# A change to a kernel

A Trainium2 kernel in Tile. Each change is traced through the code before it is run; then its result is given, and at the end why.

## The inputs

From the reference program:

~~~python
D_MODEL = 1024
BATCH = 1
SEQ = 1024
DEPTH = 1
CHUNK = 64
N_PAST_CHUNKS = 8
BAND = (N_PAST_CHUNKS + 1) * CHUNK
ATT_HEADS = 8
ATT_HEAD_DIM = 64
ATT_WIDTH = ATT_HEADS * ATT_HEAD_DIM
MAX_REL = 256
N_REL = 2 * MAX_REL + 1
DN_HEADS = 4
DN_HEAD_DIM = 128
DN_WIDTH = DN_HEADS * DN_HEAD_DIM
CONV_K = 4
D_FF = 4 * D_MODEL
EPS = 1e-6
SPLITS = [ATT_WIDTH, 2 * ATT_WIDTH, 3 * ATT_WIDTH,
          3 * ATT_WIDTH + 3 * DN_WIDTH,
          3 * ATT_WIDTH + 4 * DN_WIDTH,
          3 * ATT_WIDTH + 4 * DN_WIDTH + DN_HEADS]
IN_COLS = 3 * ATT_WIDTH + 4 * DN_WIDTH + 2 * DN_HEADS
kernel_name = "hymba_chunkattn_gdn_hybrid"
_drawn_inputs = setup_inputs
def setup_inputs(seed: int = 0) -> dict:
    key = jax.random.key(seed)
    ks = jax.random.split(key, 16)
    f32 = jnp.float32
    def nrm(k, shape, s):
        return jax.random.normal(k, shape, f32) * s
    x = nrm(ks[0], (BATCH, SEQ, D_MODEL), 1.0)
    mix_norm_gain = 1.0 + nrm(ks[1], (DEPTH, D_MODEL), 0.05)
    w_in = nrm(ks[2], (DEPTH, D_MODEL, IN_COLS), D_MODEL ** -0.5)
    att_q_gain = 1.0 + nrm(ks[3], (DEPTH, ATT_HEAD_DIM), 0.05)
    att_k_gain = 1.0 + nrm(ks[4], (DEPTH, ATT_HEAD_DIM), 0.05)
    rel_bias = nrm(ks[5], (DEPTH, ATT_HEADS, N_REL), 0.2)
    att_out_gain = 1.0 + nrm(ks[6], (DEPTH, ATT_WIDTH), 0.05)
    dn_conv_w = nrm(ks[7], (DEPTH, CONV_K, 3 * DN_WIDTH), CONV_K ** -0.5)
    dn_a_log = jnp.log(jax.random.uniform(ks[8], (DEPTH, DN_HEADS), f32, 1.0, 16.0))
    dt = jnp.exp(jax.random.uniform(ks[9], (DEPTH, DN_HEADS), f32,
                                    float(np.log(1e-3)), float(np.log(1e-1))))
    dn_dt_bias = dt + jnp.log(-jnp.expm1(-dt))
    dn_out_gain = 1.0 + nrm(ks[10], (DEPTH, DN_HEAD_DIM), 0.05)
    w_out = nrm(ks[11], (DEPTH, D_MODEL, D_MODEL), D_MODEL ** -0.5)
    ffn_norm_gain = 1.0 + nrm(ks[12], (DEPTH, D_MODEL), 0.05)
    w_ff1 = nrm(ks[13], (DEPTH, D_MODEL, D_FF), D_MODEL ** -0.5)
    w_ff2 = nrm(ks[14], (DEPTH, D_FF, D_MODEL), D_FF ** -0.5)
    return {"x": x, "mix_norm_gain": mix_norm_gain, "w_in": w_in,
            "att_q_gain": att_q_gain, "att_k_gain": att_k_gain, "rel_bias": rel_bias,
            "att_out_gain": att_out_gain, "dn_conv_w": dn_conv_w, "dn_a_log": dn_a_log,
            "dn_dt_bias": dn_dt_bias, "dn_out_gain": dn_out_gain, "w_out": w_out,
            "ffn_norm_gain": ffn_norm_gain, "w_ff1": w_ff1, "w_ff2": w_ff2}
def setup_inputs(seed=0):
    import zlib
    import numpy as np
    out = dict(_drawn_inputs(seed))
    spreads = {}
    factors = {'dn_out_gain': 2.783, 'att_k_gain': 2.688}
    for name, (base, spread) in spreads.items():
        noise = np.random.default_rng([zlib.crc32(name.encode()), seed]).standard_normal(out[name].shape)
        drawn = base * np.exp(spread * noise) if base else spread * noise
        out[name] = __import__('jax').numpy.asarray(drawn.astype(out[name].dtype))
    for name, factor in factors.items():
        out[name] = (out[name] * factor).astype(out[name].dtype)
    return out
~~~

## The kernel

This version passes the check below. Parts that the changes do not touch are left out, as marked.

~~~python
from contextlib import ExitStack
import concourse.bass as bass
import concourse.tile as tile
from concourse import bass_utils, mybir
from concourse.masks import make_identity
from concourse._compat import with_exitstack
F32 = mybir.dt.float32
F32R = mybir.dt.float32r
AF = mybir.ActivationFunctionType
ALU = mybir.AluOpType
AX = mybir.AxisListType
P = 128
SEQ = 1024
DM = 1024
NKT = DM // P
NT = SEQ // P
TH = 512
TPH = TH // P
ATT_H = 8
ATT_D = 64
MAX_REL = 256
DN_H = 4
CONV_K = 4
DFF = 4 * DM
FB = 512
EPS = 1e-6
NEG = -1.0e30
AQ, AK, AV = 0, 512, 1024
DQ, DK, DV = 1536, 2048, 2560
DG, DAB = 3072, 3584
WIN = 640
N_W = 10
ORDER = "OSMOSMFSOMOSMSL"
LATE = 2
EARLY = 5
RS = "a"
NV = 6
WV = 2.5
@with_exitstack
def hymba_kernel(
    ctx: ExitStack,
    tc: tile.TileContext,
    x: bass.AP,
    x_t: bass.AP,
    mix_gain: bass.AP,
    w_in: bass.AP,
    q_gain: bass.AP,
    k_gain: bass.AP,
    bias_win: bass.AP,
    att_gain: bass.AP,
    conv_w: bass.AP,
    a_log: bass.AP,
    dt_bias: bass.AP,
    dn_gain: bass.AP,
    w_out: bass.AP,
    ffn_gain: bass.AP,
    w_ff1: bass.AP,
    w_ff2: bass.AP,
    out: bass.AP,
):
    nc = tc.nc
    PS = bass.MemoryType.PSUM
    cpool = ctx.enter_context(tc.tile_pool(name="cpool", bufs=1))
    spool = ctx.enter_context(tc.tile_pool(name="spool", bufs=12))
    dram = ctx.enter_context(tc.tile_pool(name="dram", bufs=1, space=bass.MemoryType.DRAM))
    quarters = ctx.enter_context(tc.tile_pool(name="quarters", bufs=6))
    mixer = ctx.enter_context(ExitStack())
    slots = {"x": 2, "jq": 2, "jv": 2, "jg": 2, "raw": 2, "cv": 5, "pp": 7, "dk": 8, "wr": 3, "on": 2, "wh": N_W,
             "u": 24, "wl": N_W}
    pools = {tag: mixer.enter_context(tc.tile_pool(name="pool_" + tag, bufs=n)) for tag, n in slots.items()}
    mpool = mixer.enter_context(tc.tile_pool(name="mpool", bufs=1))
    ps_a = mixer.enter_context(tc.tile_pool(name="ps_a", bufs=3, space=PS))
    ps_t = mixer.enter_context(tc.tile_pool(name="ps_t", bufs=2, space=PS))
    ps_o = mixer.enter_context(tc.tile_pool(name="ps_o", bufs=1, space=PS))
    ps_d = mixer.enter_context(tc.tile_pool(name="ps_d", bufs=2, space=PS))
    def page(tag, name, dt=F32, w=512):
        return pools[tag].tile([P, w], dt, tag=tag, name=name, bufs=slots[tag])
    def quarter(name, dt=F32):
        return quarters.tile([P, 4 * 512], dt, tag="m", name=name, bufs=6)
    def q4(t):
        return t.rearrange("p (k c) -> p k c", k=4)
    def part(t, i):
        return t[:, i * 512:(i + 1) * 512]
    def small(st, name, n):
        return spool.tile([P, 16 if st == "t" else 8], F32, tag="sm" + st, name=name)[:, 0:n]
    def bank(pool, name):
        return pool.tile([P, 512], F32, tag="bk", name=name)
    def b4(ap):
        return ap.rearrange("p (a b) -> p a b", a=4)
    ident = cpool.tile([P, P], F32, name="ident")
    make_identity(nc, ident)
    tri_u = mpool.tile([P, P], F32, name="tri_u")
    tri_s = mpool.tile([P, P], F32, name="tri_s")
    ones = cpool.tile([P, P], F32, name="ones")
    nc.gpsimd.memset(ones, 1.0)
    for t, pat, cm, base in ((tri_u, 1, -1, 0), (tri_s, -1, 1, -1)):
        nc.gpsimd.affine_select(
            out=t, in_=ones, pattern=[[pat, P]], compare_op=ALU.is_ge,
            fill=0.0, base=base, channel_multiplier=cm,
        )
    tri_ur = mpool.tile([P, P], F32R, name="tri_ur")
    tri_sr = mpool.tile([P, P], F32R, name="tri_sr")
    nc.vector.tensor_copy(tri_ur, tri_u)
    nc.vector.tensor_copy(tri_sr, tri_s)
    mhalf = cpool.tile([P, 16], F32, name="mhalf")
    nc.gpsimd.memset(mhalf, -0.5)
    def rsqrt(st, ss, n, scale, eps, name, out=None):
        eng = nc.vector if st in RS else nc.gpsimd
        v = small(st, name + "_v", n)
        eng.tensor_scalar(v, ss, scale, eps, ALU.mult, ALU.add)
        y = small(st, name + "_y", n)
        nc.gpsimd.tensor_tensor(y, v, mhalf[:, 0:n], ALU.pow)
        t = small(st, name + "_t", n)
        r = small(st, name + "_r", n) if out is None else out
        eng.tensor_tensor(t, y, y, ALU.mult)
        if st in RS:
            nc.vector.scalar_tensor_tensor(t, t, -0.5, v, ALU.mult, ALU.mult)
            nc.vector.scalar_tensor_tensor(r, t, 1.5, y, ALU.add, ALU.mult)
            return r
        nc.gpsimd.tensor_tensor(t, t, v, ALU.mult)
        nc.gpsimd.tensor_scalar(t, t, -0.5, 1.5, ALU.mult, ALU.add)
        nc.gpsimd.tensor_tensor(r, y, t, ALU.mult)
        return r
    def split(src, hi, lo, hi_eng, lo_eng):
        if hi_eng is nc.scalar:
            nc.scalar.copy(hi, src)
        else:
            hi_eng.tensor_copy(hi, src)
        lo_eng.tensor_tensor(lo, src, hi.bitcast(F32), ALU.subtract)
    lo_turn = [0]
    def load_w(src, name, tags=("wh", "wl")):
        raw = page("wr", name + "_r")
        nc.sync.dma_start(out=raw, in_=src)
        hi = page(tags[0], name + "_h", F32R)
        lo = page(tags[1], name + "_l", F32R)
        lo_turn[0] += 1
        split(raw, hi, lo, nc.scalar, nc.gpsimd if lo_turn[0] % 2 else nc.vector)
        return hi, lo
    def mm3(ps, terms):
        n = 3 * len(terms)
        i = 0
        for (ah, al), (bh, bl) in terms:
            for a, b in ((ah, bh), (ah, bl), (al, bh)):
                nc.tensor.matmul(ps, a, b, start=(i == 0), stop=(i == n - 1))
                i += 1
    mgain = cpool.tile([P, NKT], F32, name="mgain")
    r_col = cpool.tile([P, NT], F32, name="r_col")
    r_row, w_dk, squares = [None, None], [], [[None, None], [None, None]]
    u_low = [quarter(f"ul1_{i}", F32R) for i in range(2)]
    u = [[(page("u", f"uh{hf}_{k}", F32R), part(u_low[k // 4], k % 4) if hf else page("u", f"ul{hf}_{k}", F32R))
          for k in range(NKT)] for hf in range(2)]
    def load_xt(hf, k):
        raw = page("dk", f"xt{hf}{k}")
        nc.sync.dma_start(out=raw, in_=x_t[k, :, hf * TH:(hf + 1) * TH])
        if not hf and not k:
            nc.sync.dma_start(out=mgain, in_=mix_gain)
        hi, lo = u[hf][k]
        nc.scalar.mul(hi, raw, mgain[:, k:k + 1])
        nc.vector.scalar_tensor_tensor(lo, raw, mgain[:, k:k + 1], hi.bitcast(F32), ALU.mult, ALU.subtract)
        acc = squares[hf][k % 2]
        if acc is None:
            squares[hf][k % 2] = acc = page("pp", f"xs{hf}{k}")
            nc.scalar.activation(acc, raw, AF.Square)
        else:
            nc.scalar.activation(raw, raw, AF.Square)
            (nc.gpsimd if k % 2 else nc.vector).tensor_tensor(acc, acc, raw, ALU.add)
    for k in range(NKT):
        w_dk.append(load_w(w_in[k * P:(k + 1) * P, DK:DK + 512], f"wdk_{k}"))
        load_xt(0, k)
    def row_load(src, w, name):
        t = mpool.tile([P, w], F32, name=name)
        nc.sync.dma_start(out=t, in_=src.partition_broadcast(P))
        return t
    fgain = cpool.tile([P, NKT], F32, name="fgain")
    nc.sync.dma_start(out=fgain, in_=ffn_gain)
    gqk = mpool.tile([P, 3], F32, name="gqk")
    for i, src in enumerate((q_gain, k_gain)):
        for r0 in (0, 64):
            nc.sync.dma_start(out=gqk[r0:r0 + 64, i:i + 1], in_=src)
    nc.vector.scalar_tensor_tensor(gqk[:, 2:3], gqk[:, 0:1], ATT_D ** -0.5, gqk[:, 1:2], ALU.mult, ALU.mult)
    again = mpool.tile([P, 4], F32, name="again")
    nc.sync.dma_start(out=again, in_=att_gain)
    dtb = row_load(dt_bias, DN_H, "dtb")
    nea = row_load(a_log, DN_H, "nea")
    nc.scalar.activation(nea, nea, AF.Exp)
    nc.vector.tensor_scalar(nea, nea, -1.0, None, ALU.mult)
    cw = mpool.tile([P, 12, CONV_K], F32, name="cw")
    nc.sync.dma_start(out=cw, in_=conv_w)
    nc.vector.tensor_scalar(cw, cw, 0.5, None, ALU.mult)
    dng = mpool.tile([P, 1], F32, name="dng")
    nc.sync.dma_start(out=dng, in_=dn_gain)
    wab = mpool.tile([P, NKT, 8], F32, name="wab")
    nc.sync.dma_start(out=wab, in_=w_in[:, DAB:DAB + 8].rearrange("(k p) c -> p k c", p=P))
    wab2 = mpool.tile([P, NKT, 16], F32R, name="wab2")
    split(wab, wab2[:, :, 0:8], wab2[:, :, 8:16], nc.scalar, nc.vector)
    state = [mpool.tile([P, 4, P], F32, name=f"state{i}") for i in range(2)]
    nc.gpsimd.memset(state[0], 0.0)
    q_dr = dram.tile([NT, 64, 2, 2, 512], F32, name="q_dr")
    k_dr = dram.tile([4, 2, P, SEQ], F32, name="k_dr")
    v_dr = dram.tile([NT, P, 512], F32, name="v_dr")
    dq_dr = dram.tile([NT, P, 4, P], F32, name="dq_dr")
    dv_dr = dram.tile([NT, P, 4, P], F32, name="dv_dr")
    dg_dr = dram.tile([NT, P, 4, P], F32, name="dg_dr")
    a_dr = dram.tile([NT, P, 512], F32, name="a_dr")
    x_dr = dram.tile([NT * 4, 32, 4, 32], F32, name="x_dr")
    y_dr = dram.tile([NT * 4, 32, 4, 32], F32, name="y_dr")
    kt_dr = dram.tile([NT, P, 512], F32, name="kt_dr")
    h_dr = dram.tile([2, 2, P, 4, TH], F32, name="h_dr")
    f_dr = dram.tile([DFF // P, P, SEQ], F32, name="f_dr")
    mix = [[None, None], [None, None]]
    def row_scales(squares, hf, name, col, row):
        ps = bank(ps_t, f"{name}col{hf}")
        for q in range(TPH):
            for i, acc in enumerate(squares):
                nc.tensor.matmul(ps[:, q:q + 1], acc[:, q * P:(q + 1) * P], ones[:, 0:1], start=(i == 0),
                                 stop=(i == len(squares) - 1))
        rsqrt("a", ps[:, 0:TPH], TPH, 1.0 / DM, EPS, f"{name}{hf}", col)
        ps = bank(ps_t, f"{name}row{hf}")
        for q in range(TPH):
            nc.tensor.matmul(ps[:, q * P:(q + 1) * P], col[:, q:q + 1].broadcast_to([P, P]), ident,
                             start=True, stop=True)
        nc.scalar.copy(row, ps)
    def interleave(*gens, until=None):
        done = [0.0] * len(gens)
        live = set(range(len(gens)))
        while live:
            i = min(live, key=lambda k: done[k])
            g, w = gens[i]
            try:
                done[i] += next(g) / w
            except StopIteration:
                live.discard(i)
                if i == until:
                    return
    def load_block(col, name):
        return [load_w(w_in[k * P:(k + 1) * P, col:col + 512], f"{name}_{k}") for k in range(NKT)]
    def proj_T(u, w, ct, name):
        ps = bank(ps_a, name)
        s = slice(ct * P, (ct + 1) * P)
        mm3(ps, [((w[k][0][:, s], w[k][1][:, s]), u[k]) for k in range(NKT)])
        return ps
    def proj_N(u, w, t, name):
        ps = bank(ps_a, name)
        s = slice(t * P, (t + 1) * P)
        mm3(ps, [((u[k][0][:, s], u[k][1][:, s]), w[k]) for k in range(NKT)])
        return ps
    def silu2(y, dst, name):
        th = page("cv", name + "_th")
        nc.scalar.activation(th, y, AF.Tanh)
        nc.vector.scalar_tensor_tensor(dst, th, 1.0, y, ALU.add, ALU.mult)
    def spill(dst, hf, ct, src):
        nc.sync.dma_start(out=dst[4 * hf:4 * hf + 4, :, ct, :].rearrange("c p t -> p c t"), in_=b4(src))
    def first_proj(hf, pools):
        ps = [bank(p, f"dk{hf}{ct}_ps") for ct, p in enumerate(pools)]
        for k in range(NKT):
            (ah, al), (bh, bl) = w_dk[k], u[hf][k]
            for ct in range(len(ps)):
                s = slice(ct * P, (ct + 1) * P)
                for m, (a, b) in enumerate(((ah, bh), (ah, bl), (al, bh))):
                    nc.tensor.matmul(ps[ct], a[:, s], b, start=(k + m == 0), stop=(k == NKT - 1 and m == 2))
        return ps
    def delta_proj(u, col, base, name, dst, res=None, w=None, first=None):
        w = w or load_block(col, f"w{name}")
        tl = mpool.tile([P, 4, 3], F32, name=f"tl{name}")
# ... lines 265 to 296 left out
    def gate_proj(u):
        w = load_block(DG, "wg")
        for hf in range(2):
            for ct in range(4):
                n = f"g{hf}{ct}"
                ps = proj_T(u[hf], w, ct, n + "_ps")
                y = page("cv", n + "_y")
                nc.vector.scalar_tensor_tensor(y, ps, 0.5, r_row[hf], ALU.mult, ALU.mult)
                silu2(y, y, n)
                spill(dg_dr, hf, ct, y)
                yield 5200
    def ab_proj(u):
# ... lines 309 to 320 left out
        def s3(ap):
            return ap.rearrange("p (t c) -> p t c", c=4)
        lo, hi, a, b, m, g, e = (mpool.tile([P, 32], F32, name=f"ab_{k}") for k in ("lo", "hi", "a", "b", "m", "g", "e"))
# ... lines 324 to 335 left out
        beta = mpool.tile([P, 32], F32, name="beta")
# ... lines 337 to 342 left out
        edec = mpool.tile([P, 3, 32], F32, name="edec")
        nc.scalar.activation(edec.rearrange("p a b -> p (a b)"), dps[:, 0:96], AF.Exp)
        br, br2, nbr, ned = (mpool.tile([P, 32], F32, name=k) for k in ("br", "br2", "nbr", "ned"))
        nc.vector.tensor_scalar(ned, edec[:, 0, :], -1.0, None, ALU.mult)
        gh = mpool.tile([P, 32], F32R, name="gh")
        gl = mpool.tile([P, 32], F32, name="gl")
# ... lines 349 to 351 left out
    mark = mpool.tile([P, 1], F32, name="mark")
    def att_proj(u, col, kind):
        w = load_block(col, f"wa{kind}")
        for t in range(NT):
            n = f"a{kind}{t}"
            ps = proj_N(u[t // TPH], w, t % TPH, n + "_ps")
            if kind == "v":
                vs = page("raw", n + "_s", w=516)[:, 0:512]
                nc.scalar.mul(vs, ps, r_col[:, t:t + 1])
                nc.sync.dma_start(out=v_dr[t], in_=vs)
                if t == NV - 1:
                    nc.gpsimd.tensor_copy(mark, vs[:, 0:1])
                yield 5200
# ... lines 365 to 379 left out
            hi = page("on", n + "_h", F32R)
            lo = page("dk", n + "_l", F32R)
            if kind == "q":
                nc.scalar.mul(hi, tp, gqk[:, 2:3])
# ... lines 384 to 399 left out
    def bc_mask(m):
        return m.unsqueeze(1).broadcast_to([P, 4, P])
    def bc_row(s):
        return s.unsqueeze(2).broadcast_to([P, 4, P])
    def four(ps, lhs, rhs):
        for h in range(4):
            hs = slice(h * P, (h + 1) * P)
            nc.tensor.matmul(ps[:, hs], lhs(h, hs), rhs(h, hs), start=True, stop=True)
    def four_t(ps, src):
        for h in range(4):
            nc.tensor.transpose(ps[:, h * P:(h + 1) * P], src(h), ident)
    def head(t):
        return lambda h: t[:, h * P:(h + 1) * P]
    def decay(tag, n, ab, h4, msk, lhs, eng):
        g1 = page(tag, n + "g1", F32R)
        g2 = page(tag, n + "g2", F32R)
        eng.tensor_tensor(b4(g1), bc_mask(msk), bc_row(ab["gh"][:, h4]), ALU.mult)
        nc.gpsimd.tensor_tensor(b4(g2), bc_mask(msk), bc_row(ab["gl"][:, h4]), ALU.mult)
        dp = bank(ps_d, n + "d")
        nc.tensor.matmul(dp, lhs, g1, start=True, stop=False)
        nc.tensor.matmul(dp, lhs, g2, start=False, stop=True)
        L = page(tag, n)
        nc.scalar.activation(L, dp, AF.Exp)
        return L
    last_delta = [None]
    def sumsq(sq, st, tp, n):
        last_delta[0] = nc.scalar.activation(sq, tp, AF.Square).ins
        ss = small(st, n + "_ss", 4)
        nc.vector.tensor_reduce(ss, b4(sq), AX.X, ALU.add)
        return ss
    def delta_prep(kT, ab):
        for c in range(NT):
# ... lines 432 to 440 left out
            L = decay("pp", n + "_L", ab, h4, tri_s, tri_ur, nc.vector)
# ... lines 442 to 449 left out
            A = page("pp", n + "_A")
# ... lines 451 to 483 left out
    def delta_merge(c, res):
        n = f"m{c}"
        Ap, Yp, s1 = (page("pp", n + k) for k in ("_ab", "_yb", "_s1"))
        A, Y = b4(Ap), b4(Yp)
        X = s1[:, 384:512].rearrange("p (h e) -> p h e", h=4)
# ... lines 489 to 493 left out
        for b in range(4):
            bs = slice(32 * b, 32 * b + 32)
            nc.gpsimd.tensor_copy(Y[bs, :, bs], Yc[bs])
        yield 0
        p1 = bank(ps_d, n + "_p1")
        for c0 in (0, 64):
            for h in range(4):
                nc.tensor.matmul(p1[c0:c0 + 32, 32 * h:32 * h + 32], A[c0:c0 + 64, h, c0:c0 + 32],
                                 Y[c0:c0 + 64, h, c0 + 32:c0 + 64], start=True, stop=True)
            nc.scalar.copy(s1[c0:c0 + 32, 0:128], p1[c0:c0 + 32, 0:128])
        yield 500
        p2 = bank(ps_d, n + "_p2")
        for c0 in (0, 64):
            cs = slice(c0, c0 + 32)
            for h in range(4):
                hs = slice(32 * h, 32 * h + 32)
                nc.tensor.matmul(p2[cs, hs], X[cs, h, :], s1[cs, hs], start=True, stop=True)
            nc.scalar.mul(Y[cs, :, c0 + 32:c0 + 64], p2[cs, 0:128].rearrange("p (h e) -> p h e", h=4), -1.0)
        yield 500
        tp = bank(ps_d, n + "_tp")
        for h in range(4):
            nc.tensor.transpose(tp[0:64, h * 64:h * 64 + 64], Y[0:64, h, 0:64], ident[0:64, 0:64])
        for h in range(4):
            nc.tensor.matmul(tp[0:64, 256 + h * 64:320 + h * 64], A[64:128, h, 0:64], Y[64:128, h, 64:128],
                             start=True, stop=True)
        x1 = s1
        nc.scalar.copy(x1[0:64, :], tp[0:64, :])
        yield 700
        p4 = bank(ps_d, n + "_p4")
        for h in range(4):
            hs = slice(h * 64, h * 64 + 64)
            nc.tensor.matmul(p4[0:64, hs], x1[0:64, hs], x1[0:64, 256 + h * 64:320 + h * 64],
                             start=True, stop=True)
        nc.scalar.mul(Y[0:64, :, 64:128], p4[0:64, 0:256].rearrange("p (h e) -> p h e", h=4), -1.0)
        res[c] = Yp
        yield 400
    def delta_state(c, ab, kTs, Ys, D):
        n = f"c{c}"
        T = "dk" if c < EARLY else "wh" if c + 1 < NT else "jv"
        h4 = slice(4 * c, 4 * c + 4)
        kT = kTs[c]
        S, S2 = state[c % 2], state[(c + 1) % 2]
        dq, dv, dg = (page(k, f"{n}_{k}") for k in ("jq", "jv", "jg"))
        for t, src in ((dq, dq_dr), (dv, dv_dr), (dg, dg_dr)):
            nc.sync.dma_start(out=b4(t), in_=src[c])
        ktail = page("cv", n + "_kt")
        nc.sync.dma_start(out=ktail, in_=kt_dr[c])
        tp = bank(ps_d, n + "_tpv")
        four_t(tp, head(dv))
        rr = dv
        nc.vector.tensor_tensor(b4(rr), b4(tp), bc_row(ab["br"][:, h4]), ALU.mult)
        yield 500
        pk = bank(ps_d, n + "_pk")
        four(pk, lambda h, hs: kT[:, hs], lambda h, hs: S[:, h, :])
        for h in range(4):
            hs = slice(h * P, (h + 1) * P)
            nc.vector.scalar_tensor_tensor(
                rr[:, hs], pk[:, hs], ab["nbr"][:, 4 * c + h:4 * c + h + 1], rr[:, hs],
                ALU.mult, ALU.add)
        yield 900
        pvn = bank(ps_d, n + "_pv")
        Y = Ys.pop(c)
        four(pvn, lambda h, hs: Y[:, hs], lambda h, hs: rr[:, hs])
        vn = page(T, n + "_vn")
        nc.scalar.copy(vn, pvn)
        yield 900
        pq = bank(ps_d, n + "_pq")
        four(pq, lambda h, hs: dq[:, hs], lambda h, hs: S[:, h, :])
        o = page("cv", n + "_o")
        nc.vector.tensor_tensor(b4(o), b4(pq), bc_row(ab["edec"][:, 0, h4]), ALU.mult)
        yield 900
        pS = bank(ps_d, n + "_pS")
        four(pS, lambda h, hs: ktail[:, hs], lambda h, hs: vn[:, hs])
        for h in range(4):
            nc.vector.scalar_tensor_tensor(
                S2[:, h, :], S[:, h, :], ab["edec"][:, 2, 4 * c + h:4 * c + h + 1],
                pS[:, h * P:(h + 1) * P], ALU.mult, ALU.add)
        D[c] = dq, dg, vn, o
        yield 900
    def delta_out(c, ab, kTs, D):
        n = f"c{c}"
        T = "dk" if c < EARLY else "wh" if c + 1 < NT else "cv"
        h4 = slice(4 * c, 4 * c + 4)
        kT = kTs[c]
        dq, dg, vn, o = D.pop(c)
        Lt = decay(T, n + "_Lt", ab, h4, tri_u, tri_sr, nc.gpsimd)
        yield 450
        tp = bank(ps_d, n + "_tpq")
        four_t(tp, head(dq))
        nq = rsqrt("c", sumsq(tp, "c", tp, n + "q"), 4, 1.0, EPS, n + "q")
        qs = small("c", n + "_qs", 4)
        nc.gpsimd.tensor_scalar(qs, nq, P ** -0.5, None, ALU.mult)
        q2 = small("c", n + "_q2", 4)
        nc.gpsimd.tensor_tensor(q2, qs, qs, ALU.mult)
        yield 500
        mp = bank(ps_d, n + "_mt")
        four(mp, lambda h, hs: kT[:, hs], lambda h, hs: dq[:, hs])
        att = page(T, n + "_att")
        nc.vector.tensor_tensor(att, mp, Lt, ALU.mult)
        nc.gpsimd.tensor_tensor(b4(att), b4(att), bc_mask(tri_u), ALU.mult)
        yield 900
        po = bank(ps_d, n + "_po")
        four(po, lambda h, hs: att[:, hs], lambda h, hs: vn[:, hs])
        nc.vector.tensor_tensor(o, o, po, ALU.add)
        ss = sumsq(po, "c", o, n)
        nc.gpsimd.tensor_tensor(ss, ss, q2, ALU.mult)
        f = rsqrt("c", ss, 4, 1.0 / P, EPS, n)
        nc.gpsimd.tensor_tensor(f, f, qs, ALU.mult)
        nc.gpsimd.tensor_tensor(b4(o), b4(o), bc_row(f), ALU.mult)
        D[c] = o, dg
        yield 900
    def delta_fin(c, D):
        n = f"c{c}"
        o, dg = D.pop(c)
        tp = bank(ps_d, n + "_tpo")
        four_t(tp, head(o))
        if c % TPH == 0:
            mix[c // TPH][1] = quarter(f"mixd{c // TPH}")
        nc.vector.scalar_tensor_tensor(q4(mix[c // TPH][1])[:, :, (c % TPH) * P:(c % TPH + 1) * P], b4(tp), dng,
                                       b4(dg), ALU.mult, ALU.mult)
        yield 500
    def delta_all(ab, kTs):
        Ys, D = {}, {}
        merge = delta_merge(0, Ys)
        yield from merge
        merge = delta_merge(1, Ys)
        for c in range(NT + LATE):
            gens = dict(S=delta_state(c, ab, kTs, Ys, D) if c < NT else iter(()),
                        O=delta_out(c - 1, ab, kTs, D) if 0 < c <= NT else iter(()),
                        F=delta_fin(c - LATE, D) if c >= LATE else iter(()), M=merge)
            merge = delta_merge(c + 2, Ys) if c + 2 < NT else iter(())
            gens["L"] = merge
            for k in ORDER:
                cost = next(gens[k], None)
                if cost is not None:
                    yield cost
            for k in "SOFM":
                yield from gens[k]
    def attention():
        def bias_page(tag, name):
            b = page(tag, name)
            nc.gpsimd.tensor_copy(b[:, 0:1], mark)
            return b
        def load_new(g):
            for i in range(2):
                b = bias_page("u" if g else "on", f"biasn{g}{i}")
                h = 4 * g + 2 * i
                b2 = b.rearrange("p (a b) -> p a b", a=2)
                nc.sync.dma_start(out=b2, in_=bias_win[h:h + 2, :, 384:640].rearrange("h p c -> p h c"))
                nc.gpsimd.memset(b2[0:64, :, 192:256], NEG)
                new[g].append(b)
        def load_old(g):
            for i in range(4):
                b = bias_page("u", f"biaso{g}{i}")
                nc.sync.dma_start(out=b[:, 0:384], in_=bias_win[4 * g + i, :, 0:384])
                nc.gpsimd.memset(b[64:128, 0:64], NEG)
                old[g].append(b)
        def load_keys(g, hf):
            for i in range(4):
                h = 4 * g + i
                tag = (("dk", "dk"), ("dk", "wl")) if not g else (("u", "wl"), ("dk", "dk"))
                k = page(tag[hf][i // 2], f"ks{g}{hf}{i}", F32R)
                nc.sync.dma_start(out=k.bitcast(F32), in_=k_dr[h // 2, h % 2, :, TH * hf:TH * hf + TH])
                keys[g][hf].append(k)
        def load_values(ts):
            for t in ts:
                tl = page("dk" if t < 2 else "wl", f"vt{t}")
                nc.gpsimd.tensor_copy(tl[:, 0:1], mark)
                nc.sync.dma_start(out=tl, in_=v_dr[t])
                vt.append(tl)
        def load_rest():
            load_old(0)
            load_values((2, 3))
            load_keys(0, 1)
            load_values(range(4, NT))
            load_keys(1, 0)
            load_keys(1, 1)
        keys, old, new, vt = [[[], []], [[], []]], [[], []], [[], []], []
        load_keys(0, 0)
        load_new(0)
        load_values((0, 1))
        yield 0
        tiles, outs = {}, {}
        def start(g, t):
            n = f"t{g}{t}"
            T = dict(n=n, k0=max(0, t - 4))
            T["kb"] = max(0, t - 1)
            q = page("x", n + "_q", F32R, w=DM)
            qf = q.bitcast(F32)
            for r0 in (0, 64):
                nc.sync.dma_start(out=qf[r0:r0 + 64].rearrange("p (m c) -> p m c", m=2), in_=q_dr[t, :, :, g, :])
            T["q"] = q
            T["sums"] = small("t", n + "_sum", 8)
            T["nm"] = small("t", n + "_nm", 8)
            T["s"] = {}
            tiles[g, t] = T
        def product(g, T, i, bk, off, ka, kb):
            q = T["q"]
            cost = 0
            for hf in range(2):
                a, b = max(ka, 4 * hf), min(kb, 4 * hf + 4)
                if a >= b:
                    continue
                k = keys[g][hf][i]
                o = bk[:, off + (a - ka) * P:off + (b - ka) * P]
                c = slice((a - 4 * hf) * P, (b - 4 * hf) * P)
                nc.tensor.matmul(o, q[:, i * P:(i + 1) * P], k[:, c], start=True, stop=False)
                nc.tensor.matmul(o, q[:, 512 + i * P:512 + (i + 1) * P], k[:, c], start=False, stop=True)
                cost += max(214, (b - a) * 107)
            return cost
        def score(g, t, pp):
            T = tiles[g, t]
            n, k0, kb, nm = (T[k] for k in ("n", "k0", "kb", "nm"))
            wa, wb = (kb - k0) * P, (t + 1 - kb) * P
            cost = 0
            bk = bank(ps_a, f"{n}_sb{pp}")
            sb = page("u" if g or t > 1 else "wr", f"{n}_pb{pp}")
            for e in range(2):
                i = 2 * pp + e
                c = slice(e * 256 + 256 - wb, e * 256 + 256)
                cost += product(g, T, i, bk, c.start, kb, t + 1)
                nc.vector.tensor_tensor_reduce(sb[:, c], bk[:, c], new[g][pp][:, c], -1.0, 3.0e38,
                                               ALU.add, ALU.min, nm[:, 4 + i:5 + i])
            sa = [None, None]
            if wa:
                for e in range(2):
                    i = 2 * pp + e
                    bk = bank(ps_a, f"{n}_sa{i}")
                    cost += product(g, T, i, bk, 0, k0, kb)
                    sa[e] = page("u", f"{n}_pa{i}")
                    nc.vector.tensor_tensor_reduce(sa[e][:, 0:wa], bk[:, 0:wa], old[g][i][:, 384 - wa:384], -1.0,
                                                   nm[:, 4 + i:5 + i], ALU.add, ALU.min, nm[:, i:i + 1])
            for e in range(2):
                i = 2 * pp + e
                c = slice(e * 256 + 256 - wb, e * 256 + 256)
                m = nm[:, i:i + 1] if wa else nm[:, 4 + i:5 + i]
                nc.scalar.activation(sb[:, c], sb[:, c], AF.Exp, bias=m, scale=-1.0,
                                     accum_out=T["sums"][:, 4 + i:5 + i])
                if wa:
                    nc.scalar.activation(sa[e][:, 0:wa], sa[e][:, 0:wa], AF.Exp, bias=m, scale=-1.0,
                                         accum_out=T["sums"][:, i:i + 1])
            T["s"][pp] = sa, sb
            return cost
        def value(g, t, pp):
            T = tiles[g, t]
            n, k0, kb = (T[k] for k in ("n", "k0", "kb"))
            na, nb = kb - k0, t + 1 - kb
            if pp == 0:
                T["po"] = bank(ps_o, n + "_o")
            po = T["po"]
            sa, sb = T["s"].pop(pp)
            T["spare"] = sb
            tp = bank(ps_t, f"{n}_tpb{pp}")
            for e in range(2):
                for j in range(nb):
                    c = e * 256 + 256 - (nb - j) * P
                    nc.tensor.transpose(tp[:, c:c + P], sb[:, c:c + P], ident)
            tb = page("raw", f"{n}_tb{pp}", w=516)
            w3 = [t_[:, 0:512].rearrange("p (a b) -> p a b", a=2)[:, :, 256 - nb * P:256] for t_ in (tb, tp)]
            nc.scalar.copy(*w3)
            ta = [None, None]
            if na:
                for e in range(2):
                    i = 2 * pp + e
                    tp = bank(ps_t, f"{n}_tpa{i}")
                    for j in range(na):
                        js = slice(j * P, (j + 1) * P)
                        nc.tensor.transpose(tp[:, js], sa[e][:, js], ident)
                    ta[e] = page("u", f"{n}_ta{i}")
                    if e:
                        nc.vector.tensor_copy(ta[e][:, 0:na * P], tp[:, 0:na * P])
                    else:
                        nc.scalar.copy(ta[e][:, 0:na * P], tp[:, 0:na * P])
            for j in range(na + nb):
                for e in range(2):
                    h = 4 * g + 2 * pp + e
                    c = j * P if j < na else e * 256 + 256 - (na + nb - j) * P
                    nc.tensor.matmul(po[64 * e:64 * e + 64, pp * P:(pp + 1) * P], vt[k0 + j][:, 64 * h:64 * h + 64],
                                     (ta[e] if j < na else tb)[:, c:c + P], start=(j == 0), stop=(j == na + nb - 1))
            return (na + nb) * 650
        def finish(g, t):
            T = tiles.pop((g, t))
            n, sums, po = (T[k] for k in ("n", "sums", "po"))
            tot = small("t", n + "_tot", 4)
            if T["kb"] > T["k0"]:
                nc.vector.tensor_tensor(tot, sums[:, 0:4], sums[:, 4:8], ALU.add)
                nc.vector.reciprocal(tot, tot)
            else:
                nc.vector.reciprocal(tot, sums[:, 4:8])
            if not g:
                if t % TPH == 0:
                    on = quarter(n + "_on")
                    outs.update((t + i, part(on, i)) for i in range(TPH))
            o = outs[t]
            ot = T["spare"][:, 0:256]
            nc.scalar.copy(ot, po[:, 0:256])
            po = bank(ps_t, n + "_on")
            for pp in range(2):
                nc.tensor.transpose(po[:, pp * P:(pp + 1) * P], ot[:, pp * P:(pp + 1) * P], ident)
            nc.vector.tensor_tensor(o[:, g * 256:g * 256 + 256].rearrange("p (h d) -> p h d", d=ATT_D),
                                    po[:, 0:256].rearrange("p (h d) -> p h d", d=ATT_D),
                                    tot.unsqueeze(2).broadcast_to([P, 4, ATT_D]), ALU.mult)
            if g:
                ss = small("t", n + "_oss", 1)
                nc.scalar.activation(po, o, AF.Square, accum_out=ss)
                r = rsqrt("t", ss, 1, 1.0 / 512, EPS, n)
                nc.vector.tensor_scalar(o, o, r, None, ALU.mult)
            return 0
        def turn(t):
            o = outs.pop(t)
            tp = bank(ps_t, f"t{t}_tpo")
            four_t(tp, head(o))
            if t % TPH == 0:
                mix[t // TPH][0] = quarter(f"mixa{t // TPH}")
            nc.vector.tensor_tensor(q4(mix[t // TPH][0])[:, :, (t % TPH) * P:(t % TPH + 1) * P], b4(tp),
                                    bc_row(again), ALU.mult)
            return 500
        units = [(g, t, pp) for g in range(2) for t in range(NT) for pp in range(2)]
        lag, late = 1, 2
        for i in range(len(units) + lag + late):
            if i < len(units):
                g, t, pp = units[i]
                if pp == 0:
                    start(g, t)
                    if (g, t) == (0, 2):
                        load_rest()
                    if (g, t) == (0, 6):
                        load_new(1)
                        load_old(1)
                yield score(g, t, pp)
            if lag <= i < len(units) + lag:
                g, t, pp = units[i - lag]
                yield value(g, t, pp)
                if pp:
                    yield finish(g, t)
            if i >= lag + late:
                g, t, pp = units[i - lag - late]
                if g and pp:
                    yield turn(t)
    def out_proj():
        order = (4, 5, 6, 7, 0, 1, 2, 3)
        w, parts, R = [], [], {}
        def weights(j):
            w.append([None] * NKT)
            for k in order:
                w[j][k] = load_w(w_out[k * P:(k + 1) * P, j * 512:(j + 1) * 512], f"wo{j}_{k}",
                                 (("wh", "u"), ("u", "wl"))[j])
        def mixed(hf):
            parts.append([None] * NKT)
            low = [quarter(f"ml1{b}", F32R) for b in range(2)] if hf else None
            for k in order:
                src = part(mix[hf][k // 4], k % 4)
                hi = page("u" if hf else ("pp", "cv")[k // 4], f"mh{hf}{k}", F32R)
                lo = part(low[k // 4], k % 4) if hf else page("dk", f"ml{hf}{k}", F32R)
                split(src, hi, lo, nc.scalar, nc.vector)
                parts[hf][k] = hi, lo
        def rows(j, hf, acc):
            R[j, hf] = r = quarter(f"h{j}{hf}")
            for i in range(4):
                n = f"op{j}{hf}{i}"
                s = slice(i * P, (i + 1) * P)
                xt = page("wr", n + "_x")
                nc.sync.dma_start(out=xt, in_=x_t[4 * j + i, :, hf * TH:(hf + 1) * TH])
                ps = bank(ps_a, n)
                mm3(ps, [((w[j][k][0][:, s], w[j][k][1][:, s]), parts[hf][k]) for k in order])
                nc.vector.tensor_tensor(part(r, i), ps, xt, ALU.add)
                if i == 0 and acc is None:
                    acc = page("on", n + "_q")
                    nc.scalar.activation(acc, part(r, i), AF.Square)
                else:
                    sq = page("wh", n + "_q")
                    nc.scalar.activation(sq, part(r, i), AF.Square)
                    nc.gpsimd.tensor_tensor(acc, acc, sq, ALU.add)
            nc.sync.dma_start(out=h_dr[j, hf], in_=q4(r))
            return acc
        def norm(hf, acc, js):
            row = page("on", f"hr{hf}")
            row_scales([acc], hf, "h", r_col[:, TPH * hf:TPH * hf + TPH], row)
            for j in js:
                for i in range(4):
                    r = part(R[j, hf], i)
                    nc.vector.scalar_tensor_tensor(r, r, fgain[:, 4 * j + i:4 * j + i + 1], row, ALU.mult, ALU.mult)
        weights(0)
        with tc.issue_after(last_delta[0]):
            mixed(0)
        acc = rows(0, 0, None)
        weights(1)
        acc = rows(1, 0, acc)
        norm(0, acc, (0, 1))
        mixed(1)
        acc = rows(1, 1, None)
        acc = rows(0, 1, acc)
        norm(1, acc, (0, 1))
        return dict(b11=R[0, 0], b21=R[1, 0], b12=R[0, 1], b22=R[1, 1])
    def wide(t, i):
        return t[:, i * 1024:(i + 1) * 1024]
    def two(t):
        return t.rearrange("p (k c) -> p k c", k=2)
    def ff1(R, psw, pools):
        B = {}
        count = [0]
        def page2(tag, name, dt=F32):
            pool, n = pools[tag]
            return pool.tile([P, 1024], dt, tag=tag, name=name, bufs=n)
        def parts(src, name):
            count[0] += 1
            late = count[0] % 3 == 0
            hi = page2("h2" if late else "h", name + "_h", F32R)
            lo = page2("l2" if late else "l", name + "_l", F32R)
            split(src, hi, lo, nc.scalar, nc.vector)
            return hi, lo
        def uop(key):
            if key in B:
                return B[key]
            a, b, src = {"b11": (None, None, "b11"), "b21": (None, None, "b21"), "t1": ("b12", "b11", "b11"),
                         "t2": ("b22", "b11", "b11"), "b22": (None, None, "b22"), "t3": ("b22", "b12", "b12"),
                         "t4": ("b11", "b21", "b21")}[key]
            B[key] = []
            for i in range(2):
                t = wide(R[src], i)
                if a:
                    nc.vector.tensor_tensor(t, wide(R[a], i), wide(R[b], i), ALU.subtract)
                hi = page2("u" + key, f"{key}h{i}", F32R)
                lo = page2("u" + key, f"{key}l{i}", F32R)
                split(t, hi, lo, nc.scalar, nc.gpsimd if key in ("b21", "b22") else nc.vector)
                B[key] += [(part(hi, k), part(lo, k)) for k in range(2)]
            return B[key]
        def block(sb):
            def lw(tag, name, kh, c):
                t = page2(tag, f"{name}_{sb}")
                c0 = sb * FB + c * 256
                nc.sync.dma_start(out=t.rearrange("p (k c) -> p k c", k=4),
                                  in_=w_ff1[kh * 512:(kh + 1) * 512, c0:c0 + 256].rearrange("(k p) c -> p k c", p=P))
                return t
            first = "w" if sb else "w0"
            a11 = lw(first, "wa11", 0, 0)
            a12 = lw(first, "wa12", 1, 0)
            if sb > 1:
                a21, a22 = lw("w", "wa21", 0, 1), lw("w", "wa22", 1, 1)
            yy = quarter(f"yy{sb}")
            y1, y5 = wide(yy, 0), wide(yy, 1)
            def product(name, src, key):
                n = f"{name}_{sb}"
                ps = psw.tile([P, 1024], F32, tag="bk", name=n)
                ah, al = parts(src, n + "a")
                bop = uop(key)
                for k in range(4):
                    bh, bl = bop[k]
                    for q in range(2):
                        s = slice(k * 256 + q * P, k * 256 + (q + 1) * P)
                        for m, (l, r) in enumerate(((ah, bh), (ah, bl), (al, bh))):
                            nc.tensor.matmul(part(ps, q), l[:, s], r, start=(k + m == 0), stop=(k == 3 and m == 2))
                return ps
            def emit(t, fh, th):
                nc.scalar.activation(t, t, AF.Relu)
                nc.scalar.activation(t, t, AF.Square)
                nc.scalar.dma_start(out=f_dr[sb * 4 + fh * 2:sb * 4 + fh * 2 + 2, :, th * TH:(th + 1) * TH].rearrange(
                    "q p t -> p q t"), in_=two(t))
            ps = product("q1", a11, "b11")
            nc.scalar.copy(y1, ps)
            yield
            ps = product("q2", a12, "b21")
            zz = None
            if sb > 1:
                zz = quarter(f"zz{sb}")
            z11 = wide(zz, 0) if zz is not None else page2("ut4", f"z11_{sb}")
            nc.vector.tensor_tensor(z11, y1, ps, ALU.add)
            emit(z11, 0, 0)
            yield
            if sb <= 1:
                a21, a22 = lw("w", "wa21", 0, 1), lw("w", "wa22", 1, 1)
            s1 = page2("w", f"ws1_{sb}")
            nc.vector.tensor_tensor(s1, a21, a22, ALU.add)
            ps = product("q5", s1, "t1")
            nc.scalar.copy(y5, ps)
            nc.vector.tensor_tensor(s1, s1, a11, ALU.subtract)
            ps = product("q6", s1, "t2")
            nc.vector.tensor_tensor(y1, y1, ps, ALU.add)
            nc.vector.tensor_tensor(y5, y5, y1, ALU.add)
            nc.vector.tensor_tensor(a12, a12, s1, ALU.subtract)
            ps = product("q3", a12, "b22")
            z12 = wide(zz, 1) if zz is not None else page2("ut4", f"z12_{sb}")
            nc.vector.tensor_tensor(z12, y5, ps, ALU.add)
            emit(z12, 0, 1)
            nc.vector.tensor_tensor(a21, a11, a21, ALU.subtract)
            ps = product("q7", a21, "t3")
# ... lines 980 to 992 left out
    def ff2(psw, pools):
        NK = 4
        y = {i: quarter(f"y{i}") for i in (1, 2, 3, 4, 5, 6)}
        def page2(tag, name, dt=F32):
            pool, n = pools[tag]
            return pool.tile([P, 1024], dt, tag=tag, name=name, bufs=n)
# ... lines 999 to 1006 left out
        def product(name, prep):
            t = "AB"[side[0]]
            side[0] ^= 1
            ps = [psw.tile([P, 1024], F32, tag="bk", name=f"{name}{m}") for m in range(2)]
# ... lines 1011 to 1025 left out
        def store(x, j, hf):
            for m in range(2):
                nc.sync.dma_start(out=out[0, (4 * j + 2 * m) * P:(4 * j + 2 * m + 2) * P, hf * TH:(hf + 1) * TH].rearrange(
                    "(q p) t -> p q t", p=P), in_=two(x[m]))
# ... lines 1030 to 1033 left out
            def ld(tag, name, src):
                t = page2(tag, f"{name}_{kb}")
                nc.sync.dma_start(out=two(t), in_=src)
                return t
            def fq(tag, name, k, hf):
                return [ld(tag, f"{name}{i}", f_dr[k + 2 * i:k + 2 * i + 2, :, hf * TH:(hf + 1) * TH].rearrange(
                    "q p t -> p q t")) for i in range(2)]
            def wq(tag, name, k, j):
                return [ld(tag, f"{name}{i}", w_ff2[(k + 2 * i) * P:(k + 2 * i + 2) * P, j * 512:(j + 1) * 512].rearrange(
                    "(q p) c -> p q c", p=P)) for i in range(2)]
# ... lines 1044 to 1048 left out
            def accumulate(i, ps, op=ALU.add):
                for m in range(2):
                    if kb == 0 and i in (1, 6, 7):
                        nc.scalar.copy(y[i][m], ps[m])
                    else:
                        nc.vector.tensor_tensor(y[i][m], y[i][m], ps[m], op)
            def merge(eng, i, z):
                for m in range(2):
                    eng.tensor_tensor(y[i][m], y[i][m], y[z][m], ALU.add)
            tt = nc.vector.tensor_tensor
            def prep5(i):
                s1.append(page2("s1", f"s1{i}_{kb}"))
                tt(s1[i], a21[i], a22[i], ALU.add)
                tt(b11[i], b12[i], b11[i], ALU.subtract)
                return s1[i], b11[i]
            def prep3(i):
                tt(s1[i], s1[i], a11[i], ALU.subtract)
                tt(a12[i], a12[i], s1[i], ALU.subtract)
                return a12[i], b22[i]
            def prep6(i):
                tt(b11[i], b22[i], b11[i], ALU.subtract)
                return s1[i], b11[i]
            def prep7(i):
                tt(a21[i], a11[i], a21[i], ALU.subtract)
                tt(b12[i], b22[i], b12[i], ALU.subtract)
                return a21[i], b12[i]
            def prep4(i):
                tt(b21[i], b11[i], b21[i], ALU.subtract)
                return a22[i], b21[i]
# ... lines 1078 to 1099 left out
    def ffn(R):
        with ExitStack() as st:
            psw = st.enter_context(tc.tile_pool(name="psw", bufs=4, space=PS, reuse_waits="tile"))
            def stage(st, name, sizes):
                made = {}
                for tag, n in sizes.items():
                    p = st.enter_context(tc.tile_pool(name=f"{name}_{tag}", bufs=n, reuse_waits="tile"))
                    made[tag] = p, n
                return made
# ... lines 1109 to 1112 left out
    def first_steps(gen, n):
        for _ in range(n):
            yield next(gen)
    def chained(*gens):
        for g in gens:
            yield from g
# ... lines 1119 to 1126 left out
    row_scales(squares[1], 1, "r", r_col[:, 4:8], r_row[1])
    for _ in delta_proj(u, DK, 4, "dk", None, kT, w_dk, first):
        pass
    ab = ab_proj(u)
    values = att_proj(u, AV, "v")
    delta = chained(delta_prep(kT, ab), delta_all(ab, kT))
    interleave(
        (chained(delta_proj(u, DQ, 0, "dq", dq_dr), delta_proj(u, DV, 8, "dv", dv_dr), gate_proj(u),
                 att_proj(u, AK, "k"), att_proj(u, AQ, "q"), first_steps(values, NV)), 1.0),
        (delta, 0.4), until=0)
    interleave((attention(), 1.0), (delta, 2.0), (values, WV))
    R = out_proj()
    mixer.close()
    ffn(R)
_INS = ["x", "x_t", "mix_norm_gain", "w_in", "att_q_gain", "att_k_gain", "rel_bias", "att_out_gain",
        "dn_conv_w", "dn_a_log", "dn_dt_bias", "dn_out_gain", "w_out", "ffn_norm_gain",
        "w_ff1", "w_ff2"]
_OUTS = [((1, 1024, 1024), "float32")]
# ... lines 1145 to 1162 left out
def kernel(**inputs):
# ... lines 1164 to 1170 left out
    for name in _INS:
        a = _np.ascontiguousarray(_layout(name, _np.asarray(inputs["x" if name == "x_t" else name])))
        arrays[f"in_{name}_dram"] = a
        args.append(nc.dram_tensor(f"in_{name}_dram", a.shape, _mybir.dt.from_np(a.dtype), kind="ExternalInput").ap())
    for i, (shape, dtype) in enumerate(_OUTS):
        dt = _mybir.dt.from_np(_np.dtype(dtype))
        args.append(nc.dram_tensor(f"out_{i}_dram", shape, dt, kind="ExternalOutput").ap())
# ... lines 1178 to 1183 left out
~~~

## The check

Each version is built for the chip and then run in the instruction-level simulator with its race detector on. The run must end, and the outputs must be finite and agree with the reference within bounds. A version can fail by a data race, a semaphore race, a deadlock, NaN or inf, wrong values, a read of memory that it has not written, or a refusal by the build. The simulator fills memory that was never written with NaN and refuses most reads of bytes that still belong to an earlier tile. Tile gives a tile its slot at its first write; tiles of one tag take their slots in the order in which the code first writes them, while other ready work may be reordered; a deadlock over slots is found when the kernel is built. The race detector takes semaphore waits and drains, with what follows from them, as order. Queue order serves between TensorE's matmuls and transposes, except in the row-tile case below; on another engine it does not order a compute instruction's write after an earlier compute instruction's read, whatever the distance. It also counts as data races, when nothing orders them, two engines on one PSUM bank and 32-partition quadrant, reads included; two matmuls from different row tiles of one tiling mode into one bank and quadrant; and two Pool instructions in which different Q7 cores both read or both write the same 16 partitions, the cores being counted from each operand's start partition. A wait on an engine's compute instruction covers its earlier compute instructions. Most reads of SBUF or PSUM bytes last written under another tensor's name are refused, padding included.

## Change 1, to the kernel above

~~~diff
--- before.py
+++ after.py
@@ -34,8 +34,8 @@
 LATE = 2
 EARLY = 5
 RS = "a"
-NV = 6
-WV = 2.5
+NV = 4
+WV = 6
 @with_exitstack
 def hymba_kernel(
     ctx: ExitStack,
@@ -651,7 +651,7 @@
         def load_keys(g, hf):
             for i in range(4):
                 h = 4 * g + i
-                tag = (("dk", "dk"), ("dk", "wl")) if not g else (("u", "wl"), ("dk", "dk"))
+                tag = (("u", "u"), ("dk", "wl")) if not g else (("dk", "wl"), ("dk", "dk"))
                 k = page(tag[hf][i // 2], f"ks{g}{hf}{i}", F32R)
                 nc.sync.dma_start(out=k.bitcast(F32), in_=k_dr[h // 2, h % 2, :, TH * hf:TH * hf + TH])
                 keys[g][hf].append(k)
@@ -662,9 +662,6 @@
                 nc.sync.dma_start(out=tl, in_=v_dr[t])
                 vt.append(tl)
         def load_rest():
-            load_old(0)
-            load_values((2, 3))
-            load_keys(0, 1)
             load_values(range(4, NT))
             load_keys(1, 0)
             load_keys(1, 1)
@@ -816,6 +813,10 @@
                 if pp == 0:
                     start(g, t)
                     if (g, t) == (0, 2):
+                        load_old(0)
+                        load_values((2, 3))
+                        load_keys(0, 1)
+                    if (g, t) == (0, 3):
                         load_rest()
                     if (g, t) == (0, 6):
                         load_new(1)
~~~

### Trace

1. Hunks in order.
 - Constants: `NV` 6 to 4, `WV` 2.5 to 6. These set how many `values` steps run in the first interleave, where `mark` is written, and the weight in the second interleave.
 - `load_keys` tags: keys(0,0) move from four `dk` to four `u`. keys(1,0) move from `u,u,wl,wl` to `dk,dk,wl,wl`. keys(0,1) and keys(1,1) stay.
 - `load_rest` loses `load_old(0)`, `load_values((2, 3))` and `load_keys(0, 1)`.
 - Unit (0,2) now makes those three calls, and `load_rest` moves to (0,3). Tags `u`, `dk`, `wl`; DRAM tiles `v_dr`, `k_dr`.

2. `mark` with NV=4. The generator writes it at `if t == NV - 1`, so at t=3. `first_steps(values, NV)` takes four nexts, t=0..3, and the first `interleave` returns only when generator 0 stops. So `mark` is written in the first phase, before `bias_page` or `load_values` reads it. Its source `vs[:, 0:1]` was written by `nc.scalar.mul` in the same trip.

3. Is every `v_dr[t]` written in code order before it is loaded? `load_values((0, 1))` reads v_dr[0..1] and (2,3) reads v_dr[2..3]; all four are written in the first phase. v_dr[4..7] are now written in the second interleave, so the costs must be run by hand.
 - Values: 5200/6 = 867 per step. t=4 is traced at total 0, t=5 at 867, t=6 at 1733, t=7 at 2600.
 - Attention: after the opening yield 0, score(0,0,0) 428, score(0,0,1) 428 (856), value 650 (1506), score(0,1,0) 428 and value 650 (2584), finish 0, score 428 (3012), value 1300 (4312).
 - `start(0,2)` is traced when attention resumes at 4312. `min(live, ...)` picks it only if no other total is lower, so values, at 2600, has already traced t=7 and ended at 3467.
 - `start(0,3)`: plus 856, 1300, 0, 856, 1950 gives 9274. `load_values(range(4, NT))` comes long after t=7.
 The DRAM tiles' writes precede their reads, so the dependencies are recorded.

4. Are list indices ready when used? score(0,2) reads `old[0]` and keys(0,0); `load_old(0)` runs between `start(0,2)` and that score. value(0,2) reads vt[0..2] and value(0,3) vt[0..3]; `vt` has four entries by then. keys(0,1) are first needed at t=4. vt[4] is also first needed at t=4, after (0,3). The append order 0,1,2,3,4.. is kept. keys(1,*) are needed in g=1 only.

5. Slots of `u` (24). The normalized input takes 16 for half 0 (`uh0`, `ul0`) and 8 for half 1 (`uh1`); half 1's low parts sit in `u_low`. Steps t=0..3 of values use half 0, t=4..7 use half 1. So 16 slots come free after the first phase's work, and keys(0,0) take four. The other eight come free after values t=7, whose weights are already placed.
 At (0,2) old[0] takes four. At (0,6) new[1] and old[1] take six. Long-lived: 4+4+6 = 14, leaving 10. The transient tiles: score(i) takes `sb` and two `sa`; value(i-1) adds two `ta` while its own three live. That is 3+3+2 = 8. finish(i-2) is traced before score(i), so no older spare needs a later tile. Ten covers eight, so no cycle arises here.

6. Slots of `wl` (10): values' weights hold eight until t=7. Attention asks vt2, vt3, two of keys(0,1), vt4..7, two of keys(1,0): 2+2+4+2 = 10. The first two fit at once and the rest follow values' last matmuls, which need nothing behind them in `wl`. They share `raw` and `ps_a` with attention's first units, whose tiles also wait for none of the later `wl` pages.

7. Slots of `dk` (8): vt0, vt1, two of keys(0,1), two of keys(1,0), four of keys(1,1) make 10. The first eight fit; the last two keys(1,1) wait until keys(0,1) are released, at the end of g=0. g=0 reads none of the waiting tiles, and g=1 first needs keys(1,1) at t=4. Other ready DMAs, such as the `x` tiles of `start`, need not queue behind them since slot order in `dk` does not bind tag `x` here. This closes provided nothing g=0 needs asks for `dk` later.

8. Delta also takes `dk`, for `c < EARLY`, that is c up to 4. Could a `dk` page of delta land behind keys(1,1)? Then it would wait for g=0, and afterwards `dk` is full with 2+2+4 until late in g=1. The quarter for `mixd1` would stand before `mixa0` in tag `m`, which could close a cycle.
 - `delta_out(4)` is traced in trip c=5. A full trip costs about 4100+2750+500+2100 = 9450; the start and trips 0 to 5 come to about 55,000.
 - First phase: about 44 projection steps of 5200 or 5600 at weight 0.4 give delta about 94,100 (was about 98,200). By (0,3) another 2×9274 = 18,500 is added.
 - So delta_prep would have to exceed about 57,500, 7,200 per chunk, for that order. Parts of delta_prep, delta_proj and att_proj are left out, so the exact position is not printed. The margin is likely about one trip at ordinary step costs.
 Meanwhile attention's early `dk` demand fell: only vt0, vt1 until (0,2), where six were held. `load_rest` also comes a unit later. Both moves ease delta.

9. `wh` for delta c=5,6: values' weights hold eight of ten, so the three-page `decay` may wait for values t=7. Those steps depend on no delta tile, so the wait ends.

10. Quarters (6): `u_low` 2, `kT` 2, mixd0, on0 reach six. mixd1, on4, mixa0 and mixa1 take the two of `kT` and the two of `u_low`, the latter released by values t=7, which is traced by 2600.

11. Legality of the moved keys. `page` gives [128,512] with dtype F32R in `u`, as wide as in `dk`. The DMA writes `k.bitcast(F32)` over the full page, and the matmul reads `k` of the same tile. No padding is read. `k_dr` is written wholly by the `k` projection in the first phase. The DMA's wait on the slot's earlier readers is Tile's, as is the completion wait before the matmul; the Trainium skill's DMA page says the full semaphore count means that all data landed.

12. out_proj takes eight `dk` for `mixed(0)` and `u` for weights. With six keys in `dk` until g=1 ends, mixed(0) waits longer, but attention reads nothing of out_proj. PSUM tiles, matmul groups and arithmetic are unchanged, so values stay equal.

13. Forecast: the riskiest new accesses are the v_dr[4..7] loads with only four value steps done in the first phase; the hand totals 2600 against 9274, through `min(live, key=...)`, close them. The residual risk is a slot cycle over `dk`, which step 8 makes unlikely. The version is expected to pass.

Verdict before the run: it passes the check (chance of passing: 85 in 100).

### Result

The version passed the check. It also gave the right result on a Trainium2 chip.

## Why change 1 passed

A near version produced NaN or inf:

~~~text
NonfiniteError: v_dr_293 has 65536 nan elements, 100%
~~~

From that version to this one:

~~~diff
--- before.py
+++ after.py
@@ -36,5 +36,5 @@
 RS = "a"
 NV = 4
-WV = 2.5
+WV = 6
 @with_exitstack
 def hymba_kernel(
@@ -663,7 +663,4 @@
                 vt.append(tl)
         def load_rest():
-            load_old(0)
-            load_values((2, 3))
-            load_keys(0, 1)
             load_values(range(4, NT))
             load_keys(1, 0)
@@ -817,4 +814,8 @@
                     start(g, t)
                     if (g, t) == (0, 2):
+                        load_old(0)
+                        load_values((2, 3))
+                        load_keys(0, 1)
+                    if (g, t) == (0, 3):
                         load_rest()
                     if (g, t) == (0, 6):
~~~

`load_values(range(4, NT))` could most easily have broken. It reads `v_dr[4]` to `v_dr[7]`, which with `NV = 4` are written only in the second `interleave`. Tile records a dependency on a write only if the code traces that write first; this is inferred from the code and the near run. `min(live, key=lambda k: done[k])` sets the order.

The near version has `NV = 4` and `WV = 2.5`, so a values step adds 5200/2.5 = 2080. Pages 4, 5, 6 and 7 are traced at totals 0, 2080, 4160 and 6240. Attention reaches `start(0,2)` at 4312, where the near `load_rest` already asks for pages 4 to 7. Page 7 is not yet written. The message fits: 65536 = 128 × 512 is exactly one page of `v_dr`, 100% NaN. That it is page 7 is likely, since the message gives no index.

Here `WV = 6` makes the step about 867, so page 7 is traced at 2600, before 4312. `if (g, t) == (0, 3):` moves the load to 9274 as well. By this count either edit alone would order page 7's write first (6240 < 9274, or 2600 < 4312). Neither was run alone. The kernel before the change kept the load at (0,2) safely with `NV = 6`: only pages 6 and 7 remained, traced at 0 and 2080.

The trace in hindsight. Step 3 decided it: it simulated the interleave by its costs and found page 7 at 2600 against loads at 9274, with 4312 for `start(0,2)`. A recount confirms 428+428+650+428+650+428+1300 = 4312, and 856+1300+856+1950 more gives 9274. Step 8 rested partly on left-out lines of `delta_prep`, `delta_proj` and `att_proj`, and on "ordinary step costs"; its own figures (9450 per full trip, 94,100 for 44 steps) recount correctly. The pass settles that no slot cycle over `dk`, `wl`, `wh` or `u` stops this build, but not the exact margin. The chip run gave the right result.

To carry over. When a change alters interleave weights, a generator's head start or the place of a DRAM load, run the generators' cost totals by hand and check that every page's write is traced before its load, the last page above all.
